# A change to a kernel

A Trainium2 kernel in Tile. Each change is traced through the code before it is run; then its result is given, and at the end why.

## The inputs

From the reference program:

~~~python
D_MODEL = 1024
BATCH = 1
SEQ = 256
DEPTH = 2
CHUNK = 64
N_A_LAYERS = DEPTH // 2
N_B_LAYERS = DEPTH - N_A_LAYERS
GMLP_BLOCK = 128
GMLP_WIDTH = D_MODEL
GMLP_GROUPS = 8
GMLP_GROUP_DIM = GMLP_WIDTH // GMLP_GROUPS
N_HEADS = 16
HEAD_DIM = D_MODEL // N_HEADS
LEFT_CHUNKS = 8
BAND = (LEFT_CHUNKS + 1) * CHUNK
PAD = LEFT_CHUNKS * CHUNK
REL_CLIP = 128
REL_SIZE = 2 * REL_CLIP + 1
D_FF = ((8 * D_MODEL // 3 + 127) // 128) * 128
CONV_WIDTH = 3
EPS = 1e-6
NEG_INF = -1e30
PLE_DIM = 256
SB_HEADS = 8
SB_HEAD_DIM = 64
SB_WIDTH = SB_HEADS * SB_HEAD_DIM
RW_HEADS = 8
RW_HEAD_DIM = 64
RW_WIDTH = RW_HEADS * RW_HEAD_DIM
RW_DECAY_LORA = 64
RW_AAA_LORA = 64
RW_GATE_LORA = 160
RW_GN_EPS = 64e-5
RW_IN = 3 * RW_WIDTH + RW_DECAY_LORA + RW_AAA_LORA + RW_GATE_LORA
HYB_IN = 3 * SB_WIDTH + RW_IN
HYB_OUT = SB_WIDTH + RW_WIDTH
MLA_HEADS = 16
MLA_NOPE = 64
MLA_ROPE = 32
MLA_V = 64
MLA_Q_RANK = 384
MLA_KV_RANK = 256
MLA_DOWN = MLA_Q_RANK + MLA_KV_RANK + MLA_ROPE
def setup_inputs(seed=0):
    out = dict(first_inputs(seed))
    for name, value in second_inputs(seed + 1).items():
        if name != "x":
            out[name + "_2"] = value
    return out
def setup_inputs(seed=0):
    import zlib
    import numpy as np
    out = dict(_drawn_inputs(seed))
    spreads = {}
    factors = {'a_v_norm_g': 5.007,
     'a_b_s': 7.592,
     'kv_norm_g': 8.0,
     'b_norm_g': 8.0,
     'f_conv_b': 5.26,
     'ffn_conv_b_2': 8.0,
     'ple_gate_norm_2': 5.866,
     'rw_a0_2': 4.227,
     'rw_k_k_2': 2.999,
     'rw_ln_w_2': 3.168,
     'rw_ln_b_2': 8.0,
     'mla_q_norm_2': 8.0,
     'mla_kv_norm_2': 5.198}
    for name, (base, spread) in spreads.items():
        noise = np.random.default_rng([zlib.crc32(name.encode()), seed]).standard_normal(out[name].shape)
        drawn = base * np.exp(spread * noise) if base else spread * noise
        out[name] = __import__('jax').numpy.asarray(drawn.astype(out[name].dtype))
    for name, factor in factors.items():
        out[name] = (out[name] * factor).astype(out[name].dtype)
    return out
~~~

## The kernel

This version passes the check below. Parts that the changes do not touch are left out, as marked.

~~~python
import math
from collections import deque
from contextlib import ExitStack, contextmanager
import numpy as np
import concourse.bass as bass
import concourse.tile as tile
from concourse import mybir
F32 = mybir.dt.float32
F32R = mybir.dt.float32r
I32 = mybir.dt.int32
AF = mybir.ActivationFunctionType
ALU = mybir.AluOpType
# ... lines 13 to 15 left out
PSUM = bass.MemoryType.PSUM
P = 128
S = 256
D = 1024
KD = D // P
# ... lines 21 to 25 left out
ROW = 128
# ... lines 27 to 52 left out
def _shape_consts():
# ... lines 54 to 70 left out
    t = np.arange(64)[None, :]
    c["gmask"] = np.concatenate([(r < t), (r <= t)], 1).astype(f)
    c["amask"] = -(t < r).astype(f)
    c["eye64"] = (r == t).astype(f)
    for l in (4, 5):
        b = 1 << l
        off = (r // (2 * b) == t // (2 * b)) & ((r // b) % 2 == 0) & ((t // b) % 2 == 1)
        c[f"lev{l}"] = (off | (r == t)).astype(f)
    km = np.zeros((P, P), f)
    km[:64] = i[:64, None] % 32 == i[None, :] % 32
    c["kmap"] = km
    inv = (np.float64(10000.0) ** (-np.arange(16) / 16)).astype(f)
    sgn = np.where(np.arange(32) < 16, -1.0, 1.0)
    cols = np.zeros((P, 8), f)
    cols[:, 0] = inv[i % 16]
    for e, (c0, s0) in enumerate(((64, 96), (32, 0))):
        ph, a, one = np.zeros(P), np.zeros(P), np.ones(P)
        ph[c0:c0 + 32] = math.pi / 2
        a[c0:c0 + 32] = 1.0
        a[s0:s0 + 32] = sgn
        one[c0:c0 + 32] = 0.0
        one[s0:s0 + 32] = 0.0
        cols[:, 1 + 3 * e], cols[:, 2 + 3 * e], cols[:, 3 + 3 * e] = ph, a, one
    c["rope"] = cols
    return c
CONSTS = _shape_consts()
CGROUP = {
    "c0": ["ident", "ones", "hones"],
    "c1": ["sbmask", "anti", "bones", "sel", "reset", "gmask", "amask", "eye64", "lev4", "lev5"],
    "c2": ["causal", "kmap", "rope"],
}
FFN1_PLACES = (0, 13, 27, 29, 32, 32, 37, 40, 46, (0, 4, 9, 17), (16,))
FFN2_PLACES = 0, 13, 27, 29, 32, 32, 37, 40, 44, (0, 1, 5, 11), (16, 226, 258)
GMLP_ORDER = """
x.0 x.1 val.0.0 x.2 val.0.1 x.3 val.0.2 val.0.3 x.4 x.5 val.0.4 val.0.5 x.6 x.7 val.0.6 val.0.7 val.1.0 ns val.1.1
val.1.2 val.1.3 vev.0 nb val.1.4 val.1.5 val.1.6 val.1.7 up.0 vev.1 vn up.1 up.2 mix.0 up.3 gate.0 gate.1 up.4 mix.1
up.5 gate.2 gate.3 mix.2 up.6 gate.4 gate.5 mix.3 up.7 gate.6 gate.7 oa.0 oa.1 oa.2 ob.0 ob.1 ob.2 oa.3 ob.3 oa.4 ob.4
oa.5 ob.5 oa.6 ob.6 oa.7 ob.7
"""
ATT_ORDER = """
val.0.0 val.1.0 val.0.1 val.0.2 val.1.1 ns val.0.3 val.0.4 val.0.5 val.1.2 val.0.6 nb k.0 xq val.1.3 val.0.7 val.1.4
val.1.5 val.1.6 q.0 val.1.7 vev.1 k.1 ss.0 q.1 k.2 vev.0 ss.1 q.2 t.0.0 t.0.1 k.3 ss.2 q.3 pv.0 t.1.0 t.1.1 k.4 ss.3 q.4
pv.1 t.2.0 t.2.1 k.5 ss.4 q.5 pv.2 t.3.0 t.3.1 k.6 ss.5 q.6 pv.3 t.4.0 t.4.1 k.7 ss.6 q.7 pv.4 t.5.0 t.5.1 ss.7 pv.5
t.6.0 t.6.1 oa.0 pv.6 t.7.0 t.7.1 oa.2 pv.7 oa.1 ob.0 ob.1 ob.2 oa.5 ob.5 oa.3 oa.7 ob.3 oa.4 ob.4 oa.6 ob.6 ob.7
"""
MLA_ORDER = """
dn.0.0.0.3 dn.1.0.0.3 dn.1.1.0.3 dn.1.1.3.5 dn.1.0.3.5 dn.0.0.3.5 dn.1.0.5.7 ns dn.0.1.0.3 dn.0.1.3.5 dn.0.0.5.7
dn.1.0.7.8 dn.1.1.5.7 dn.0.1.5.7 dn.0.0.7.8 dn.0.1.7.8 nb dn.1.1.7.8 ev.0 ev.1 dn.2.0.0.3 dn.2.0.3.5 dn.2.1.0.3 xkv
dn.2.0.5.7 dn.2.1.3.5 dn.2.0.7.8 dn.2.1.5.7 dn.2.1.7.8 ev.2 nkv xq val.1.0 kr nq val.0.0 val.0.1 val.1.1 bkv k.0 vev.0
bq q.0.1 q.1.0 q.0.0 q.3.0 s.0.1 k.1 q.1.1 s.0.0 s.1.1 q.2.1 t.0.1 s.1.0 k.2 q.2.0 k.3 t.0.0 k.4 q.4.1 s.2.1 pv.0
t.1.0 t.1.1 s.2.0 q.3.1 q.4.0 s.3.1 s.3.0 k.5 t.2.1 s.4.1 q.5.0 pv.1 t.2.0 q.5.1 s.4.0 pv.2 t.3.1 s.5.1 t.3.0 q.6.0
q.7.0 q.6.1 k.6 pv.3 t.4.0 s.5.0 vev.1 t.4.1 q.7.1 t.5.1 s.6.0 pv.4 t.5.0 k.7 s.6.1 pv.5 t.6.0 s.7.0 oa.2 t.6.1 s.7.1
pv.6 t.7.0 oa.0 t.7.1 pv.7 oa.1 ob.1 ob.2 ob.0 oa.6 oa.3 ob.3 oa.4 ob.4 oa.5 ob.5 ob.6 oa.7 ob.7
"""
HYB_ORDER = """
kx.0.0.0.4 kx.0.0.4.7 kx.0.0.7.8 btw.1 kx.0.1.0.4 kx.0.1.4.7 kx.1.0.0.4 kx.1.0.4.7 kx.1.1.0.4 kx.0.1.7.8 kx.1.1.4.7
kx.1.1.7.8 kx.1.0.7.8 btw.2 rx.0.0 rx.0.1 wal.0 kx.1.2 kn.3 wal.1 kn.2 kx.0.2 rx.1.0 kn.0 kn.1 wal.2 lora_.1 rx.0.2
lora_.0 rx.1.1 rx.1.2 knf vx.0.0 prep.1 vx.0.1 vx.0.2 lora_.2 prep.0 vx.1.0 lora_.3 gl.0 prep.2 prep.3 vx.1.1 gp.0
qa.2 am.0 am.1 vx.1.2 gp.2 qa.0 gp.3 val.3 val.2 invl kv.0.0 val.0 kv.0.1 kv.0.2 kv.0.3 kv.0.4 bv.1 gl.2 kv.0.5 kv.0.6
val.1 gp.1 kv.0.7 qa.1 invc kv.1.0 jk.0 bt.0.1 bt.0.0 invs jk.1 btw.3 kv.1.1 lw_.4.0 bv.0 lw_.4.1 qa.3 kv.1.2 sz.0.1
kv.1.3 sz.1.1 kv.1.4 bt.1.0 ly.0 lz.0 jk.2 sz.0.0 gt.0 lw_.5.0 ly.1 ck.0 lz.1 kv.1.5 bt.1.1 lz.0 lw_.5.1 kv.1.6 kv.1.7
lz.1 sz.1.0 ct.0 jk.3 jv.0 cs_.0 cy.0 jv.1 ck.1 sp.0 ct.1 gt.2 sz.2.0 cs_.1 cy.1 sz.2.1 ck.2 sp.1 ct.2 sz.3.0 gn.0
cs_.2 gt.1 sz.3.1 cy.2 ck.3 sp.2 ct.3 gt.3 gv.0 cy.3 sp.3 gvf.0 gn.1 ob.1.0 pp.2.0 gv.1 pp.0.0 ob.0.0 pp.0.1 gvf.1
ob.0.1 ob.1.1 pp.2.1 pp.1.0 pf.0.0 pp.1.1 pf.0.1 pf.2.0 pf.1.0 pf.3.0.0 pf.1.1 pf.2.1 pf.3.1.0
"""
class Sums:
    def __init__(self, net, tag="sqa"):
        self.net, self.tag, self.acc = net, tag, None
    def add(self, h, scale=1.0):
        net = self.net
        sq = net.t(net.sp, [P, S], self.tag if self.acc is None else "sq")
        net.nc.scalar.activation(sq, h, AF.Square, scale=scale)
        if self.acc is not None:
            a2 = net.t(net.sp, [P, S], self.tag)
            net.nc.vector.tensor_tensor(a2, self.acc, sq, ALU.add)
            sq = a2
        self.acc = sq
    def total(self, ps):
        for t in range(2):
            self.net.mm(ps[:, t:t + 1], self.acc[:, t * P:t * P + P], self.net.cst["ones"][:, 0:1])
    def mean(self, dim):
        net = self.net
        ps = net.pa([P, 2])
        self.total(ps)
        x = net.t(net.sp, [P, 2], "msq")
        net.nc.vector.tensor_scalar(x, ps, 1.0 / dim, EPS, ALU.mult, ALU.add)
        return x
class Norm:
    def __init__(self, net, gains, n=KD, own=False):
        self.net, self.gains, self.own, self.sums, self.X = net, gains, own, Sums(net), []
        self.take(0, n)
    def take(self, i0, i1):
        for i in range(i0, i1):
            h = self.net.h[i]
            self.X.append(self.net.split(h, self.gains[:, i:i + 1], self.own))
            self.sums.add(h)
    def scale(self):
        self.rT = self.net.newton(self.sums.mean(D), 2)
        self.dg = self.net.diag(self.rT, True)
    def spread(self):
        self.rb = self.net.bcast(dg=self.dg)
    def pair(self):
        return self.rb.unsqueeze(1).to_broadcast([P, 2, S])
class Last:
    def __init__(self, net, p):
        self.net, self.p, self.sq, self.n = net, p, [], 0
        self.hg = net.t(p, [P, KD, S], "hg", bufs=1)
        self.ps = net.po([P, 2])
    def add(self, i, n):
        net = self.net
        h = net.hh[i // HT][:, i % HT:i % HT + n]
        sq = net.t(self.p, [P, 2, S], "hsq", bufs=3)[:, 0:n]
        net.nc.scalar.activation(sq, h, AF.Square)
        self.sq += [sq[:, j] for j in range(n)]
        for j in range(n):
            net.nc.scalar.activation(self.hg[:, i + j], h[:, j], AF.Copy, scale=net.col("final_norm_2", (), i + j))
    def total(self, n):
        net = self.net
        for x in self.sq[self.n:n]:
            for t in range(2):
                net.mm(self.ps[:, t:t + 1], x[:, t * P:t * P + P], net.cst["ones"][:, 0:1], start=self.n + t == 0,
                       stop=self.n == KD - 1)
            self.n += 1
    def write(self):
# ... lines 195 to 197 left out
        x = net.t(net.sp, [P, 2], "msq")
        v.tensor_scalar(x, self.ps, 1.0 / D, EPS, ALU.mult, ALU.add)
        y, z, w, r = (net.t(net.sp, [P, 8], f"nwy{k}_8")[:, 0:2] for k in (0, 1, 2, 0))
# ... lines 201 to 207 left out
        for t in range(2):
            ps = net.pa([P, P])
            net.mm(ps, net.cst["ones"], dg[:, t])
            for k in range(2):
                o = net.t(self.p, [P, KD // 2, P], "out", bufs=4)
                ks = slice(k * KD // 2, (k + 1) * KD // 2)
                v.tensor_tensor(o, self.hg[:, ks, t * P:t * P + P], ps.unsqueeze(1).to_broadcast([P, KD // 2, P]), ALU.mult)
                (net.nc.sync, net.nc.scalar)[k].dma_start(out=out[:, ks, t], in_=o)
class Hidden:
    def __init__(self, net, p):
        self.net, self.p, self.H, self.pr = net, p, [], None
    def product(self, x, y):
        self.pr = self.net.t(self.p, [P, S], "pr", bufs=3)
        self.net.nc.vector.tensor_tensor(self.pr, x, y, ALU.mult)
    def high(self):
        if self.pr is not None:
            self.H.append([self.net.t(self.p, [P, S], n, F32R, bufs=KF) for n in ("hh", "hl")])
            self.net.nc.scalar.activation(self.H[-1][0], self.pr, AF.Copy)
    def low(self):
        if self.pr is not None:
            hh, hl = self.H[-1]
            self.net.nc.vector.tensor_tensor(hl, self.pr, hh.bitcast(F32), ALU.subtract)
            self.pr = None
# ... lines 231 to 234 left out
class Embed:
# ... lines 236 to 240 left out
        self.E, self.sums = [], Sums(net, "sqb")
    def step(self, i):
        net = self.net
        v, a = net.nc.vector, net.nc.scalar
        if i in (4, 7, 10, 13):
            j = (i - 4) // 3 * 2
            ps = net.pa([P, 2, S])
# ... lines 248 to 262 left out
class Net:
    def __init__(self, ctx, tc, d, nchunks):
# ... lines 265 to 272 left out
        self.odd = {"sp": pool("sp_odd", 2)}
# ... lines 274 to 277 left out
        self.sp = pool("sp", 2)
# ... lines 279 to 290 left out
        self.btw = {}
        self.cst = {}
# ... lines 293 to 296 left out
    def t(self, pool, shape, tag, dt=F32, **k):
        if math.prod(shape[1:]) % ROW:
            pool = self.odd.get(pool.name, pool)
        return pool.tile(shape, dt, tag=tag, name=self.uid(tag), **k)
# ... lines 301 to 308 left out
    def pa(self, shape=(P, 512)):
        self.turn ^= 1
        return (self.ps if self.turn else self.pt)(shape)
    def mm(self, out, lhsT, rhs, start=True, stop=True):
        self.nc.tensor.matmul(out, lhsT=lhsT, rhs=rhs, start=start, stop=stop, skip_group_check=True)
    def load_consts(self, pool, group):
        w = sum(CONSTS[n].shape[1] for n in CGROUP[group])
        ct = self.t(pool, [P, w if pool is self.cp else -(-w // ROW) * ROW], "cst_" + group, bufs=1)[:, 0:w]
        ins = self.nc.scalar.dma_start(out=ct, in_=self.d[group])
        o = 0
        for n in CGROUP[group]:
            k = CONSTS[n].shape[1]
            self.cst[n] = ct[:, o:o + k]
# ... lines 322 to 365 left out
    def gemm_tile(self, X, ps, name, idx, cols, first=True, k0=0, ks=None, n=None, nudge=()):
# ... lines 367 to 374 left out
    def gemm_pair(self, X, ps, name, idx, parts, late=False, mid=None, at=0):
        n = len(X)
        for ks in ((0, n - 1), (n - 1, n)) if late else ((0, n),):
            for j, cols in enumerate(parts):
# ... lines 379 to 424 left out
    def newton(self, x, n, out=None, alone=False):
        v, sp = self.nc.vector, self.sp
        new = lambda tag, dt=F32: self.t(sp, [P, max(n, 8)], f"nw{tag}{max(n, 8)}", dt)[:, 0:n]
# ... lines 428 to 432 left out
        ys = [new(f"y{k}_") for k in range(3)]
# ... lines 434 to 444 left out
        sums = Sums(self)
# ... lines 446 to 449 left out
    def diag(self, rT, alone=False):
        dg = self.t(self.sp, [P, 2, P], "dg")
        for t in range(2):
            last = self.nc.vector.tensor_scalar(dg[:, t], self.cst["ident"], rT[:, t:t + 1], None, ALU.mult)
# ... lines 454 to 456 left out
    def bcast(self, rT=None, dg=None):
        dg = self.diag(rT) if dg is None else dg
        ps = self.pa([P, S])
        self.mm(ps, self.cst["ones"], dg.rearrange("p a b -> p (a b)"))
        rb = self.t(self.sp, [P, S], "rb", bufs=3)
# ... lines 462 to 465 left out
    def proj_residual(self, X, name, idx, tiles=range(KD), late=False):
# ... lines 467 to 491 left out
    def gmlp(self):
# ... lines 493 to 495 left out
        X = nm.X
        with self.phase("gmlp", 8) as p:
            ws = self.t(p, [P, 8, P], "ws", bufs=1)
            bs = self.t(p, [P, 8, P], "bs", bufs=1)
            vt = [self.t(p, [P, D], "vt") for _ in range(2)]
# ... lines 501 to 515 left out
            def val(hf, k):
                if k == 0:
                    R["v", hf] = [(self.pa if hf else self.pg)() for _ in range(2)]
# ... lines 519 to 548 left out
            def mix(q):
                ps = self.pa([P, 2, 2, P])
# ... lines 551 to 564 left out
            env = dict(x=x, val=val, vev=vev, vn=vn, up=up, mix=mix, gate=gate, ns=nm.scale, nb=nm.spread)
            self.steps(GMLP_ORDER, env | self.out_steps(G, "a_w_out", (0,)))
    def out_steps(self, X, name, idx, nudge=None):
        out = {}
        def oa(i, k=KD - 2):
            out[i] = self.pg([P, S])
            self.gemm_tile(dict(enumerate(X)), out[i], name, idx, ((i * P, P),), ks=(0, k), n=KD, nudge=(2,) if i == nudge else ())
        def ob(i, k=KD - 2):
            self.gemm_tile(X, out[i], name, idx, ((i * P, P),), ks=(k, KD))
            self.add_h(i, out[i])
        return dict(oa=oa, ob=ob)
# ... lines 576 to 580 left out
    def value_steps(self, p, X, name, idx, cols, scale):
        vv = [self.t(p, [P, D], "vv") for _ in range(2)]
        ps2 = {}
        def val(hf, k):
            if k == 0:
                ps2[hf] = [(self.pa if hf else self.pg)() for _ in range(2)]
            self.align(4)
            self.gemm_rows(dict(enumerate(X)), ps2[hf], name, idx, hf, (k, k + 1), len(X), cols)
# ... lines 589 to 591 left out
        return vv, val, vev
    def head_steps(self, p, parts, vv, name, idx, nudge):
# ... lines 594 to 596 left out
        def ss(i):
            both = [(e, self.ps([P, 384]), *parts(i, e)) for e in range(2)]
            for e, ps, q, k, bias in both:
                self.mm(ps[:, 0:128], q[:, 0:P], k[:, 0:P])
            for e, ps, q, k, bias in both:
                self.mm(ps[:, 128:384], q[:, P:S], k)
            for e, ps, q, k, bias in both:
# ... lines 604 to 610 left out
        def soft(i, e, ps, bias):
# ... lines 612 to 615 left out
            blocks = (slice(0, 128), slice(128, 384))
            for j, c in enumerate(blocks):
                v.tensor_tensor_reduce(s_[:, c], ps[:, c], bias[:, c], -1.0, 3e38, ALU.add, ALU.min, m[:, j:j + 1])
            for j, c in enumerate(blocks):
# ... lines 620 to 626 left out
        def t(i, e):
            WT[i, e] = self.turned(p, W[i, e], (0, 1, 2), "wt", 4)
# ... lines 629 to 632 left out
    def attention_block1(self):
# ... lines 634 to 636 left out
        with self.phase("att1", 16) as p:
            vv, val, vev = self.value_steps(p, nm.X, "w_kv", (), lambda hf, j: ((D + hf * 512 + j * P, P),), lambda: nm.rT)
            Xq, K, Q, B = [], {}, {}, {}
            def xq():
                bg = self.cols("b_norm_g")
                for i, h in enumerate(self.h):
# ... lines 643 to 661 left out
            env = dict(val=val, vev=vev, xq=xq, k=k, q=q, ns=nm.scale, nb=nm.spread)
            self.steps(ATT_ORDER, env | self.head_steps(p, parts, vv, "b_w_o", (0,), 5))
    def turned(self, p, w, order, tag, bufs):
        pt = self.pt([P, 384])
        for b, s in enumerate(order):
            self.nc.tensor.transpose(pt[:, b * P:b * P + P], w[:, s * P:s * P + P], self.cst["ident"])
# ... lines 668 to 680 left out
    def gated_layer(self, nm, hid, name, l, down, stages, last, func, engines, places, extra=lambda i: None, late=lambda: None):
# ... lines 682 to 685 left out
        with self.tc.manual_schedule(engines=engines):
# ... lines 687 to 697 left out
            for n, (i, j, k) in enumerate(seq):
# ... lines 699 to 707 left out
            for n, (j, k) in enumerate(sorted(((j, k) for j in range(2) for k in range(KF)), key=lambda x: x[1] >= KF - 2)):
# ... lines 709 to 718 left out
    def ffn1(self, l):
# ... lines 720 to 722 left out
        with self.phase(f"ffn1_{l}") as p:
            pads = [self.t(p, [P, 2, S + 2], f"pad{i}", bufs=1) for i in range(3)]
            for t in pads:
# ... lines 726 to 728 left out
            def scaled(i, ps):
                v.tensor_tensor(pads[i % 3][:, :, 2:], ps, nm.pair(), ALU.mult)
                if i > 1:
                    hid.product(*C.pop(i - 1))
            def conv(i, ps):
                if i == 1:
                    hid.product(*C.pop(0))
                cc, pad = [], pads[i % 3]
# ... lines 737 to 742 left out
                for n, j in enumerate((1, 0)):
# ... lines 744 to 748 left out
            def act(i, ps):
                hid.low()
                sg = self.t(p, [P, S], "sg")
                a.activation(sg, C[i][0], AF.Silu)
                C[i][0] = sg
            self.gated_layer(nm, hid, "f_w_in", l, ("f_w_down", (l,)), (scaled, conv, act),
                             lambda: hid.last(*C.pop(KF - 1)), AF.Silu, {E.PE, E.Activation, E.DVE}, FFN1_PLACES)
    def between(self, step):
        v, sp, B = self.nc.vector, self.sp, self.btw
        gf = self.cols("final_norm_g", ())
        if step == 0:
            g = self.t(sp, [P, KD], "gg", bufs=1)
# ... lines 761 to 763 left out
            for i, h in enumerate(self.h):
# ... lines 765 to 767 left out
        if step == 1:
            ps = self.pa([P, 4])
            for k in range(2):
                B["sums"][k].total(ps[:, 2 * k:2 * k + 2])
            x = self.t(sp, [P, 4], "msq4", bufs=1)
            y = self.t(sp, [P, 2], "msq")
# ... lines 774 to 785 left out
    def ffn2(self, l, late=lambda p: None):
# ... lines 787 to 789 left out
        with self.phase(f"ffn2_{l}", KD) as p:
            pads = [self.t(p, [P, 2, S + 2], f"pad{i}", bufs=1) for i in range(3)]
            for t in pads:
# ... lines 793 to 795 left out
            def scaled(i, ps):
                v.tensor_tensor(pads[i % 3][:, :, 2:], ps, nm.pair(), ALU.mult)
                if i > 1:
                    hid.product(C.pop(i - 1), pads[(i - 1) % 3][:, 0, 2:])
            def conv(i, ps):
                if i == 1:
                    hid.product(C.pop(0), pads[0][:, 0, 2:])
                pad = pads[i % 3]
# ... lines 804 to 811 left out
            def act(i, ps):
                hid.low()
                ge = self.t(p, [P, S], "sg")
# ... lines 815 to 817 left out
            self.gated_layer(nm, hid, "ffn_w_in_2", l, ("ffn_w_out_2", (l,)), (scaled, conv, act),
                             lambda: hid.last(C.pop(KF - 1), pads[(KF - 1) % 3][:, 0, 2:]), AF.Gelu, {E.PE}, FFN2_PLACES, emb.step, lambda: late(p))
# ... lines 820 to 831 left out
            self.gemm_pair(nm.X, ps, "ple_w_gate_2", (l,), [(c,) for c in cols], late=i == 0, mid=mid, at=4)
            return ps
        def gate(i, n, ps):
            z = self.t(p, [P, 2, S], "ple_z")[:, 0:n]
            v.tensor_tensor(z, ps, nm.pair()[:, 0:n], ALU.mult)
            th = self.t(p, [P, 2, S], "ple_t")[:, 0:n]
            a.activation(th, z, AF.Tanh, scale=0.5)
            ge = self.t(p, [P, 2, S], "ple_g")[:, 0:n]
            v.scalar_tensor_tensor(ge, th, 1.0, E[i // 2][:, i % 2:i % 2 + n], ALU.add, ALU.mult)
            h = self.hh[i // HT][:, i % HT:i % HT + n]
            v.tensor_tensor(h, h, ge, ALU.add)
            if last:
                if i == KD - 1:
                    self.tc.keep_in_program_order(a.preload_act_table(AF.Sqrt))
                last.add(i, n)
        first = product(0, 2)
        nm.scale()
        second = product(2, 2, nm.spread)
        gate(0, 2, first)
        gate(2, 2, second)
        for i, n in ((4, 2), (6, 1), (7, 1)):
            ps = product(i, n)
            if last:
                last.total(i - 2)
            gate(i, n, ps)
    def hybrid(self):
        nc, d, cst = self.nc, self.d, self.cst
        v, a, g = nc.vector, nc.scalar, nc.gpsimd
        self.between(0)
        with self.phase("hyb") as p:
            self.hybrid_body(p, self.btw["X"])
    def hybrid_body(self, p, X):
        nc, d, cst = self.nc, self.d, self.cst
        v, a, g = nc.vector, nc.scalar, nc.gpsimd
        self.load_consts(p, "c1")
        NTM, NST, NB2 = 10, 5, 18
        f1 = lambda dt=F32: self.t(p, [P, S], "f1", dt, bufs=20)
        tm = lambda *sh: self.t(p, list(sh) or [P, S], "tm", bufs=NTM)
        b2 = lambda *sh: self.t(p, [P, *sh], "b2", bufs=NB2)
        st = lambda: self.t(p, [P, 384], "st", bufs=NST)
        one = lambda name, *sh: self.t(p, list(sh), name, bufs=1)
        c64 = lambda x: x.rearrange("p (c t) -> p c t", t=64)
        half = lambda e: slice(64 * e, 64 * e + 64)
        lora, g2a = b2(512), b2(512)
        g2b = self.t(p, [32, 512], "b2", bufs=NB2)
        for x, n in ((lora, "lora"), (g2a, "g2a"), (g2b, "g2b")):
            a.dma_start(out=x, in_=d[n])
        hw0, ha0, hka, omk = (one(n, P, 4) for n in ("hw0", "ha0", "hka", "omk"))
        v.tensor_scalar(hw0, self.cols("rw_w0_2", n=4), 0.5, None, ALU.mult)
        v.tensor_scalar(ha0, self.cols("rw_a0_2", n=4), 0.5, None, ALU.mult)
        v.tensor_scalar(hka, self.cols("rw_k_a_2", n=4), 0.5, None, ALU.mult)
        v.tensor_scalar(omk, hka, -1.0, 1.0, ALU.mult, ALU.add)
        omu = one("omu", P, 15)
        v.tensor_scalar(omu, self.cols("rw_mu_2", n=15), -1.0, 1.0, ALU.mult, ALU.add)
# ... lines 886 to 895 stand in the diff
        zero = b2(512)
        g.memset(zero, 0.0)
        for i, x in enumerate((dY, dZ)):
            y = x.rearrange("t e a b -> (t e) (a b)")
            for k in range(2):
                nc.sync.dma_start(out=y[:, k * 512:k * 512 + 512], in_=zero)
        SV = one("SV", P, 4, 4, 2, 64)
        RW0 = 1536
        R = dict(kx={}, rx={}, vx={}, gl={}, qa={}, kv={}, kr={}, vr={}, ENL={}, TA={}, KP={}, KR={}, BK={}, GR={}, GB={},
                 MA={}, Y={}, Y2={}, Z={}, W={}, G1={}, BG={}, bo={}, BV={}, BT={}, ST={}, YC={}, OB={}, out={}, ps={}, ps2={})
        cnt = [0]
        def mixed(step, *parts, ks=None):
            n, key = len(parts), parts[0][0]
            if step < 2:
                if step == 0 and not (ks and ks[0]):
                    R["ps"][key] = self.pg([P, n, S])
                self.gemm_tile(X, R["ps"][key][:, step], "hyb_w_in_2", (0,), parts[step][1], first=step == 0, ks=ks)
                return None
            pad = pads[cnt[0] % 2]
            cnt[0] += 1
            v.tensor_tensor(pad[:, 0:n, 1:], R["ps"][key], self.btw["rb"].unsqueeze(1).to_broadcast([P, n, S]), ALU.mult)
            out = []
            for i, (muj, pieces) in enumerate(parts):
                x = tm()
                a.activation(x, pad[:, i, 1:], AF.Copy, scale=omu[:, muj:muj + 1])
                xm = f1()
                v.scalar_tensor_tensor(xm, pad[:, i, 0:S], self.col("rw_mu_2", (0,), muj), x, ALU.mult, ALU.add)
                out.append(xm)
            return out
        def stream(name, o, q, step, *ks):
            x = mixed(step, *((4 * o + j, ((RW0 + 512 * o + j * P, P),)) for j in (2 * q, 2 * q + 1)), ks=ks)
            if x:
                R[name][2 * q], R[name][2 * q + 1] = x
        def rx(q, step):
            stream("rx", 0, q, step)
        def kx(q, step, *ks):
            stream("kx", 1, q, step, *ks)
        def vx(q, step):
            stream("vx", 2, q, step)
        def wal(step):
            x = mixed(step, (12, ((RW0 + 1536, P),)), (13, ((RW0 + 1664, P),)))
            if x:
                R["wal"] = x[0]
                R["tw"] = tm(64, S)
                a.activation(R["tw"], R["wal"][0:64], AF.Tanh)
                gates(0, x[1])
        def gl(step):
            x = mixed(step, (14, ((RW0 + 1792, 32), (-1, 96))))
            if x:
                gates(1, *x)
        def gates(i, x):
            n = 32 if i else P
            s = one(f"sg{i}", n, S)
            a.activation(s, x[0:n], AF.Tanh, scale=0.5)
            a.activation(s, s, AF.Copy, scale=0.5, bias=0.5)
            R["gl"][i] = s
        def btw(step):
            self.between(step)
        def lora_(j):
            js = slice(j * P, j * P + P)
            ps = self.pa([P, S])
            self.mm(ps, lora[0:64, js], R["tw"])
            th = tm()
            a.activation(th, ps, AF.Tanh, scale=0.5, bias=hw0[:, j:j + 1])
            lw = tm()
            a.activation(lw, th, AF.Copy, scale=-0.5 * CDEC, bias=-0.5 * CDEC)
            L = tm()
            v.tensor_tensor_scan(L, cst["reset"], lw, 0.0, ALU.mult, ALU.add)
            a.activation(E[:, j, :, 1:65], c64(L), AF.Exp)
            en = f1()
            a.activation(en, L, AF.Exp, scale=-1.0)
            R["ENL"][j] = en
            ps = self.pa([P, S])
            self.mm(ps, lora[64:128, js], R["wal"][64:128])
            ta = f1()
            a.activation(ta, ps, AF.Tanh, scale=0.5, bias=ha0[:, j:j + 1])
            R["TA"][j] = ta
        def kn(j):
            if "psn" not in R:
                R["psn"] = self.po([P, 2, 8])
            sq = tm()
            a.activation(sq, R["kx"][j], AF.Square, scale=self.col("rw_k_k_2", (0,), j))
            for t in range(2):
                self.mm(R["psn"][:, t, 2 * j:2 * j + 2], sq[:, t * P:t * P + P], cst["hones"])
        def knf():
            x = self.t(p, [P, 16], "kn")
            v.tensor_scalar(x, R["psn"].rearrange("p a b -> p (a b)"), 1e-24, None, ALU.max)
            R["rk"] = self.rows(p, self.newton(x, 16, alone=True))
        def prep(j):
            ps = self.pa([P, S])
            self.mm(ps, cst["sel"][0:8, j * P:j * P + P], R["rk"])
            kxj, rxj, ta, en = R["kx"][j], R["rx"][j], R["TA"][j], R["ENL"][j]
            kk = tm()
            v.scalar_tensor_tensor(kk, kxj, self.col("rw_k_k_2", (0,), j), ps, ALU.mult, ALU.mult)
            KR, BK = b2(4, 2, 64), self.t(p, [P, 4, 3, 64], "BK", bufs=5)
            v.tensor_tensor(KR[:, :, 0], c64(kk), E[:, j, :, 0:64], ALU.mult)
            g.tensor_tensor(KR[:, :, 1], c64(rxj), E[:, j, :, 1:65], ALU.mult)
            ba = tm()
            v.scalar_tensor_tensor(ba, ta, 1.0, kk, ALU.add, ALU.mult)
            v.scalar_tensor_tensor(BK[:, :, 0], c64(ba), 0.5, c64(en), ALU.mult, ALU.mult)
            a.copy(BK[:, :, 2], BK[:, :, 0])
            m = tm()
            a.activation(m, ta, AF.Identity, scale=hka[:, j:j + 1], bias=omk[:, j:j + 1])
            kp = tm()
            v.tensor_tensor(kp, kxj, m, ALU.mult)
            v.tensor_tensor(BK[:, :, 1], c64(kp), c64(en), ALU.mult)
            rkk = f1()
            v.scalar_tensor_tensor(rkk, rxj, self.col("rw_r_k_2", (0,), j), kp, ALU.mult, ALU.mult)
            R["KP"][j], R["KR"][j], R["BK"][j] = rkk, KR, BK
# ... lines 1005 to 1021 stand in the diff
            ps = self.pa([P, 8, 64])
            for jc in range(8):
                j, c = 2 * q + jc // 4, jc % 4
                for e in range(2):
                    self.mm(ps[half(e), jc], R["KR"][j][half(e), c, 0], R["BK"][j][half(e), c, 2 * e])
            na = b2(8, 64)
            v.tensor_tensor(na, ps, bc8("amask"), ALU.mult)
            for e in range(2):
                (nc.sync, a)[e].dma_start(out=dA[:, e, 8 * q:8 * q + 8], in_=na[half(e)])
            R["MA"][q] = b2(8, 64)
            g.tensor_tensor(R["MA"][q], na, bc8("eye64"), ALU.add)
        blk = lambda x, tb: x[tb * 16:tb * 16 + 16, :, :, tb * 16:tb * 16 + 16].rearrange("t e j s -> (e j) t s")
        def invl():
            R["inv"] = [tm(P, 16, 16) for _ in range(4)]
            T = R["inv"][1]
            g.memset(T, 0.0)
            g.memset(T.rearrange("p t s -> p (t s)")[:, 0:256:17], 1.0)
            for tb in range(4):
                (nc.sync, a)[tb % 2].dma_start(out=R["inv"][0][tb * 32:tb * 32 + 32], in_=blk(dA, tb))
        def invc():
            IA, T, TT, tp = R["inv"]
            tf = tp.rearrange("p t s -> p (t s)")
            for t in range(1, 16):
                x = tf[:, 0:t * t].rearrange("p (c s) -> p c s", c=t)
                v.tensor_tensor(x, IA[:, t, 0:t].unsqueeze(1).to_broadcast([P, t, t]),
                                T[:, 0:t, 0:t].rearrange("p s c -> p c s"), ALU.mult)
                v.tensor_reduce(T[:, t, 0:t], x, AX.X, ALU.add)
            v.tensor_copy(TT, T.rearrange("p t s -> p s t"))
            for tb in range(4):
                nc.sync.dma_start(out=blk(dY, tb), in_=T[tb * 32:tb * 32 + 32])
                a.dma_start(out=blk(dZ, tb), in_=TT[tb * 32:tb * 32 + 32])
        def invs():
            for q in range(2):
                R["Y"][q], R["Z"][q] = b2(8, 64), b2(8, 64)
                for e in range(2):
                    nc.sync.dma_start(out=R["Y"][q][half(e)], in_=dY[:, e, 8 * q:8 * q + 8])
                    a.dma_start(out=R["Z"][q][half(e)], in_=dZ[:, e, 8 * q:8 * q + 8])
        def pairs(lhs, rhs):
            ps = self.pa([P, 8, 64])
            for jc in range(8):
                for e in range(2):
                    self.mm(ps[half(e), jc], lhs[half(e), jc], rhs[half(e), jc])
            return ps
        def lw_(l, q):
            ps = pairs(R["MA"][q], R["Z"][q])
            R["W"][q] = b2(8, 64)
            v.tensor_tensor(R["W"][q], ps, bc8(f"lev{l}"), ALU.mult)
        def lz(q):
            ps = pairs(R["Y"][q], R["W"][q])
            R["Y"][q] = R["Y2"][q]
            R["Z"][q] = b2(8, 64)
            a.copy(R["Z"][q], ps)
        def ly(q):
            ps = pairs(R["W"][q], R["Y"][q])
            R["Y2"][q] = b2(8, 64)
            a.copy(R["Y2"][q], ps)
        def val(j):
            ps = self.pa([P, 4, 2, 64])
            x = R["vx"][j]
            for c in range(4):
                cs = slice(c * 64, c * 64 + 64)
                self.mm(ps[64:128, c, 0], x[0:64, cs], cst["ident"][0:64, 0:64])
                self.mm(ps[0:64, c, 1], x[64:128, cs], cst["ident"][64:128, 64:128])
            a.copy(SV[64:128, j, :, 0], ps[64:128, :, 0])
            a.copy(SV[0:64, j, :, 1], ps[0:64, :, 1])
            ps = self.pa([P, S])
            self.mm(ps, cst["bones"], R["KP"][j])
            R["bo"][j] = f1()
            v.tensor_tensor(R["bo"][j], ps, x, ALU.mult)
        def gt(j):
            js = slice(j * P, j * P + P)
            ps = self.pa([P, S])
            self.mm(ps, g2a[:, js], R["gl"][0], stop=False)
            self.mm(ps, g2b[:, js], R["gl"][1], start=False)
            q, jj = divmod(j, 2)
            if jj == 0:
                R["G1"][q], R["BG"][q] = b2(2, S), b2(2, S)
            a.activation(R["G1"][q][:, jj], ps, AF.Copy, scale=self.col("rw_ln_w_2", (0,), j))
            v.scalar_tensor_tensor(R["BG"][q][:, jj], R["bo"][j], self.col("rw_ln_b_2", (0,), j), ps, ALU.add, ALU.mult)
        def bv(q):
            ps = self.pa([P, 2, 4, 64])
            for jj in range(2):
                j = 2 * q + jj
                for c in range(4):
                    self.mm(ps[0:64, jj, c], R["GB"][j][64:128, c], SV[64:128, j, c, 0])
                    self.mm(ps[64:128, jj, c], R["GB"][j][0:64, c], SV[0:64, j, c, 1])
            R["BV"][q] = b2(2, 4, 64)
            a.copy(R["BV"][q], ps)
        def bt(e, i):
            ps = self.pa([P, 2, 3, 64])
            for jj in range(2):
                for c in range(3):
                    nc.tensor.transpose(ps[:, jj, c], R["BK"][2 * i + jj][half(e), c, e:e + 2].rearrange("p a b -> p (a b)"),
                                        cst["ident"][half(e), half(e)])
            if e == 0:
                R["BT"][i] = self.t(p, [P, 2, 2, 3, 64], "BK", bufs=5)
            a.copy(R["BT"][i][:, e], ps)
        each = [(j, e) for j in range(4) for e in range(2)]
        def ck(c):
# ... lines 1121 to 1124 left out
            else:
                ps = self.pa([P, 4, 64])
                for j, e in each:
                    self.mm(ps[half(e), j], R["KR"][j][half(e), c, 0], R["S0"][half(e), j])
# ... lines 1129 to 1131 left out
        def ct(c):
            ps = self.pa([P, 4, 64])
            for j, e in each:
                self.mm(ps[half(e), j], R["Z"][j // 2][half(e), (j % 2) * 4 + c], R["rhs"][half(e), j])
            a.activation(SV[64:128, :, c, 1], ps[64:128], AF.Copy, scale=-1.0)
            v.tensor_scalar(SV[0:64, :, c, 0], ps[0:64], -1.0, None, ALU.mult)
        def cs_(c):
            ps = self.pa([P, 4, 64])
            for j, e in each:
                self.mm(ps[half(e), j], R["BT"][j // 2][:, e, j % 2, c], SV[:, j, c, e])
            dec = E[:, :, c, 64:65].to_broadcast([P, 4, 64])
# ... lines 1143 to 1150 left out
        def cy(c):
            if c == 0:
                R["y"] = [b2(2, S) for _ in range(2)]
            yps = self.po([P, 4, 64])
            for j, e in each:
                self.mm(yps[half(e), j], SV[:, j, c, e], R["GR"][j, e][:, c], start=j == 0, stop=c == 0)
            for j, e in each if c else ():
                self.mm(yps[half(e), j], R["S0"][half(e), j], R["KR"][j][half(e), c, 1], start=False)
# ... lines 1159 to 1162 left out
        def gn(t):
            for q in range(2):
                y = R["y"][q][:, :, tok(t)]
                ps = self.pa([P, 2, P])
                self.mm(ps, cst["bones"], y)
                R["YC"][q, t] = tm(P, 2, P)
                v.scalar_tensor_tensor(R["YC"][q, t], ps, -1.0 / 64, y, ALU.mult, ALU.add)
        def gv(t):
            psv = self.pa([P, 8])
            for q in range(2):
                sq = tm(P, 2, P)
                a.activation(sq, R["YC"][q, t], AF.Square)
                for jj in range(2):
                    j = 2 * q + jj
                    self.mm(psv[:, 2 * j:2 * j + 2], sq[:, jj], cst["hones"])
            x = self.t(p, [P, 8], "gv")
            v.tensor_scalar(x, psv, 1.0 / 64, 64e-5, ALU.mult, ALU.add)
            R["gr"] = self.newton(x, 8, alone=True)
        def gvf(t):
            R["rv"] = self.rows(p, R["gr"])
        def ob(q, t):
            ps = self.pa([P, 2, P])
            for jj in range(2):
                j = 2 * q + jj
                self.mm(ps[:, jj], cst["sel"][0:8, j * P:j * P + P], R["rv"])
            yn, y2, o = (tm(P, 2, P) for _ in range(3))
            v.tensor_tensor(yn, ps, R["YC"][q, t], ALU.mult)
            v.tensor_tensor(y2, yn, R["G1"][q][:, :, tok(t)], ALU.mult)
            v.tensor_tensor(o, y2, R["BG"][q][:, :, tok(t)], ALU.add)
            for jj in range(2):
                j = 2 * q + jj
                if t == 0:
                    R["OB"][j] = (f1(F32R), f1(F32R))
                self.split_plain(o[:, jj], *(x[:, tok(t)] for x in R["OB"][j]))
        def qa(j):
            ps = self.pg([P, S])
            self.gemm_tile(X, ps, "hyb_w_in_2", (0,), ((j * P, P),))
            q = f1()
            v.scalar_tensor_tensor(q, ps, 0.125, self.btw["rb"], ALU.mult, ALU.mult)
            R["qa"][j] = q
        def kv(o, k):
            if k == 0:
                R["ps2"][o] = [self.pg() for _ in range(2)]
            self.align(4)
            self.gemm_rows(X, R["ps2"][o], "hyb_w_in_2", (0,), 512 + 512 * o, (k, k + 1))
            if k == KD - 1:
                R["kv"][o] = []
                for t in range(2):
                    x = b2(512)
                    a.activation(x, R["ps2"][o][t], AF.Copy, scale=self.btw["rT"][:, t:t + 1])
                    R["kv"][o].append(x)
        def jk(j):
            ps = self.pa([P, S])
            for t in range(2):
                self.mm(ps[:, (1 - t) * P:(2 - t) * P], R["kv"][0][t][:, j * P:j * P + P], cst["anti"])
            x = f1()
            a.copy(x, ps)
            R["kr"][j] = x
        def jv(t):
            ps = self.pa()
            self.mm(ps, cst["anti"], R["kv"][1][1 - t])
# ... lines 1224 to 1229 stand in the diff
            self.mm(ps[:, 128:384], R["qa"][j][half(e), P:S], R["kr"][j][half(e)])
            th = st()
# ... lines 1232 to 1245 stand in the diff
            self.pv_heads([self.turned(p, R["ST"][j, e], (0, 2, 1), "st", NST) for e in range(2)],
                          [[R["vr"][t][:, j * P + 64 * e:j * P + 64 * e + 64] for t in (1, 0)] for e in range(2)],
                          OA, (f1(F32R), f1(F32R)))
        def out(q, j, ks):
            if (j, ks[0]) == (0, 0):
                R["out"][q] = self.pg([P, 2, S])
            X = dict(enumerate(OA)) if ks[1] == 4 else OA + [R["OB"][k] for k in range(4)]
            self.gemm_tile(X, R["out"][q][:, j], "hyb_w_out_2", (0,), (((2 * q + j) * P, P),), first=j == 0, ks=ks, n=KD)
        def pp(q, j):
            out(q, j, (0, 4))
        def pf(q, j, k0=4):
            out(q, j, (k0, KD))
            self.add_h(2 * q + j, R["out"][q][:, j])
        self.steps(HYB_ORDER, dict(locals()))
    def rows(self, p, r):
        n = r.shape[1] // 8
        ps = self.pa([8, n * P])
        for t in range(n):
            self.nc.tensor.transpose(ps[:, t * P:t * P + P], r[:, t * 8:t * 8 + 8], self.cst["ident"])
        o = self.t(p, [8, 2 * P], "rows", bufs=1)[:, 0:n * P]
        self.nc.scalar.copy(o, ps)
        return o
    def align(self, n):
        while len(self.spec) % n:
            self.w(None, None, 0, ())
    def rope_tables(self, p, tmp):
        nc, d, cst = self.nc, self.d, self.cst
        v, a = nc.vector, nc.scalar
        self.load_consts(p, "c2")
        new = lambda tag, dt=F32: self.t(tmp, [P, S], tag, dt)
        pi = new("ra", I32)
        nc.sync.dma_start(out=pi, in_=d["pos"].partition_broadcast(P))
        pf = new("rb_")
        self.tc.keep_in_program_order(v.tensor_copy(pf, pi))
        rc = cst["rope"]
        ang = new("rc")
        v.tensor_scalar(ang, pf, rc[:, 0:1], None, ALU.mult)
        kf = new("rb_")
        v.tensor_scalar(kf, ang, 1.0 / (2 * math.pi), None, ALU.mult)
        ki = new("ra", I32)
        v.tensor_copy(ki, kf)
        kf2 = new("rd")
        v.tensor_copy(kf2, ki)
        C1 = 6.28125
        C2 = 0.0019350051879882812
        C3 = 2 * math.pi - C1 - C2
        r0 = ang
        for cc in (C1, C2, C3):
            r1 = new("rc")
            v.scalar_tensor_tensor(r1, kf2, -cc, r0, ALU.mult, ALU.add)
            r0 = r1
        self.tabs = []
        for e in range(2):
            x = new("ra")
            v.tensor_scalar(x, r0, rc[:, 1 + 3 * e:2 + 3 * e], None, ALU.add)
            for cmp, sg in ((ALU.is_gt, -1.0), (ALU.is_lt, 1.0)):
                m = new("rb_")
                v.tensor_scalar(m, x, -sg * math.pi, sg * 2 * math.pi, cmp, ALU.mult)
# ... lines 1304 to 1317 left out
    def mla_body(self, p, nm):
        nc, cst, tabs = self.nc, self.cst, self.tabs
        v, a = nc.vector, nc.scalar
        swap = lambda c: ((c + 16, 16), (c, 16))
        R = {}
# ... lines 1323 to 1333 left out
        def parts(c, gain, X):
            gs, sums = self.cols(gain, n=len(c)), Sums(self)
            for i, x in enumerate(c):
# ... lines 1337 to 1357 left out
        ks = [[self.t(p, [P, S], "kh", bufs=6) for _ in range(3)] for _ in range(2)]
        def kr():
            psk = self.po([P, S])
            self.mm(psk, cst["kmap"][0:64], R["km"])
            for k in range(3):
                for e in range(2):
                    r2 = slice(64 - 64 * e, 128 - 64 * e)
                    a.copy(ks[e][k][r2], psk[r2])
# ... lines 1366 to 1378 left out
        vv, val, vev = self.value_steps(
            p, Xkv, "mla_w_ukv_2", (0,),
            lambda hf, j: tuple(((8 * hf + 2 * j + u) * P + 64, 64) for u in range(2)), lambda: R["rkT"])
        env = dict(dn=dn, ev=ev, xkv=xkv, xq=xq, nkv=nkv, nq=nq, bkv=bkv, bq=bq, kr=kr, k=k, q=q, val=val, vev=vev,
                   ns=nm.scale, nb=nm.spread)
        heads = self.head_steps(p, lambda i, e: (Q[i, e], ks[e][i % 3], cst["causal"]), vv, "mla_w_o_2", (0,), 6)
        self.steps(MLA_ORDER, env | heads)
    def run(self, stages=("gmlp", "f0", "att", "f1", "hyb", "g0", "mla", "g1")):
# ... lines 1387 to 1393 left out
        if "f1" in stages:
# ... lines 1395 to 1412 left out
def pack_weights(inputs, spec, nchunks):
    wall = np.zeros((nchunks, P, CT, P), np.float32)
    for i, (name, idx, k0, pieces) in enumerate(spec):
# ... lines 1416 to 1421 left out
        at = 0
# ... lines 1423 to 1447 left out
    of = inputs["b_rel_bias"][0][:, np.clip(q + P - k, -128, 128) + 128]
# ... lines 1449 to 1480 left out
~~~

## The check

Each version is built for the chip and then run in the instruction-level simulator with its race detector on. The run must end, and the outputs must be finite and agree with the reference within bounds. A version can fail by a data race, a semaphore race, a deadlock, NaN or inf, wrong values, a read of memory that it has not written, or a refusal by the build. The simulator fills memory that was never written with NaN and refuses most reads of bytes that still belong to an earlier tile. Tile gives a tile its slot at its first write; tiles of one tag take their slots in the order in which the code first writes them, while other ready work may be reordered; a deadlock over slots is found when the kernel is built. The race detector takes semaphore waits and drains, with what follows from them, as order. Queue order serves between TensorE's matmuls and transposes, except in the row-tile case below; on another engine it does not order a compute instruction's write after an earlier compute instruction's read, whatever the distance. It also counts as data races, when nothing orders them, two engines on one PSUM bank and 32-partition quadrant, reads included; two matmuls from different row tiles of one tiling mode into one bank and quadrant; and two Pool instructions in which different Q7 cores both read or both write the same 16 partitions, the cores being counted from each operand's start partition. A wait on an engine's compute instruction covers its earlier compute instructions. Most reads of SBUF or PSUM bytes last written under another tensor's name are refused, padding included.

## Change 1, to the kernel above

~~~diff
--- before.py
+++ after.py
@@ -886,10 +886,10 @@
         pads = [one(f"rpad{i}", P, 2, S + 1) for i in range(2)]
         for t in pads:
             g.memset(t[:, :, 0:1], 0.0)
-        EX = [one(f"EX{i}", P, 386) for i in range(2)]
-        for x in EX:
-            g.memset(x[:, 0:1], 1.0)
-            g.memset(x[:, 129:130], 1.0)
+        EX = one("EX", P, 388)
+        g.memset(EX[:, 0:1], 1.0)
+        blocks = lambda x: x[:, 0:387].rearrange("p (c s) -> p c s", s=129)[:, :, 0:P]
+        whole = lambda x: x.rearrange("p (c s) -> p c s", s=P)
         E = one("E", P, 4, 4, 65)
         g.memset(E[:, :, :, 0:1], 1.0)
         dA, dY, dZ = (self.t(self.drp, [64, 2, 16, 64], n) for n in ("dA", "dY", "dZ"))
@@ -1005,17 +1005,19 @@
         def gp(j):
             KR, BK = R["KR"][j], R["BK"][j]
             gb = c64(f1())
-            gm = lambda o: cst["gmask"][:, o:o + 64].unsqueeze(1).to_broadcast([P, 4, 64])
-            both = [self.pa([P, 4, P]) for _ in range(2)]
+            pr, pk = self.pa([P, 2, 4, 64]), self.pa([P, 4, 64])
             for c in range(4):
                 for e in range(2):
-                    self.mm(both[e][:, c], BK[half(e), c, e:e + 2], KR[half(e), c])
-            for e, ps in enumerate(both):
-                gr = self.t(p, [P, 4, 64], "GR", bufs=8)
-                v.tensor_tensor(gr, ps[:, :, 64:128], gm(64), ALU.mult)
-                r2 = half(1 - e)
-                v.tensor_tensor(gb[r2], ps[r2, :, 0:64], gm(0)[r2], ALU.mult)
-                R["GR"][j, e] = gr
+                    self.mm(pr[:, e, c], BK[half(e), c, e:e + 2], KR[half(e), c, 1])
+            for c in range(4):
+                for e in range(2):
+                    self.mm(pk[half(1 - e), c], BK[half(e), c, 1], KR[half(e), c, 0])
+            gm = lambda o, n: cst["gmask"][:, o:o + 64].unsqueeze(1).to_broadcast([P, n, 64])
+            gr = self.t(p, [P, 8, 64], "GR", bufs=4)
+            v.tensor_tensor(gr, pr.rearrange("p e c t -> p (e c) t"), gm(64, 8), ALU.mult)
+            v.tensor_tensor(gb, pk, gm(0, 4), ALU.mult)
+            for e in range(2):
+                R["GR"][j, e] = gr[:, 4 * e:4 * e + 4]
             R["GB"][j] = gb
         bc8 = lambda m: cst[m].unsqueeze(1).to_broadcast([P, 8, 64])
         def am(q):
@@ -1224,6 +1226,7 @@
             x = b2(512)
             a.copy(x, ps)
             R["vr"][t] = x
+        OM = []
         def sz(j, e):
             ps = self.ps([P, 384])
             self.mm(ps[:, 0:128], R["qa"][j][half(e), 0:P], R["kr"][j][half(e), P:S])
@@ -1232,14 +1235,17 @@
             a.activation(th, ps, AF.Tanh, scale=0.5)
             sg = th
             v.scalar_tensor_tensor(sg, th, 1.0, cst["sbmask"], ALU.add, ALU.mult)
-            b = st()
-            v.tensor_scalar(b, sg, -1.0, 1.0, ALU.mult, ALU.add)
-            ex = EX[e]
-            v.tensor_tensor_scan(ex[:, 1:129], b[:, 0:128], b[:, 0:128], 1.0, ALU.mult, ALU.bypass)
-            v.tensor_tensor_scan(ex[:, 130:386], b[:, 128:384], b[:, 128:384], 1.0, ALU.mult, ALU.bypass)
+            if not OM:
+                OM.extend(x.rearrange("p a b -> p (a b)")[:, 0:388] for x in pads)
+                g.memset(OM[1], 0.0)
+                g.memset(OM[1][:, 128:129], 1.0)
+                g.memset(OM[0][:, 128:129], 0.0)
+                g.memset(OM[0][:, 257:258], 1.0)
+            ex, (om, back) = EX, OM
+            v.tensor_scalar(blocks(om), whole(sg), -1.0, 1.0, ALU.mult, ALU.add)
+            v.tensor_tensor_scan(ex[:, 1:386], om[:, 0:385], back[:, 0:385], 1.0, ALU.mult, ALU.add)
             w = sg
-            v.tensor_tensor(w[:, 0:128], sg[:, 0:128], ex[:, 0:128], ALU.mult)
-            v.tensor_tensor(w[:, 128:384], sg[:, 128:384], ex[:, 129:385], ALU.mult)
+            v.tensor_tensor(whole(w), whole(sg), blocks(ex), ALU.mult)
             R["ST"][j, e] = w
         OA = []
         def sp(j):
~~~

### Trace

1. The hunks, in order.
- Hunk 1: two `EX` tiles [P, 386] become one `EX` [P, 388], with only column 0 preset to 1.0. It adds the views `blocks` (three runs of 128 at step 129) and `whole`.
- Hunk 2 (`gp`): two PSUM tiles `both[e]` [P, 4, 128] become `pr` [P, 2, 4, 64] and `pk` [P, 4, 64]. The 8 matmuls become 16. Tag `GR` goes from 8 slots of [P, 4, 64] to 4 slots of [P, 8, 64]. `gb` is written in one VectorE op.
- Hunk 3: an empty list `OM`.
- Hunk 4 (`sz`): the `st()` tile `b` is removed. The `rpad0` and `rpad1` tiles are reused as `om` and `back`, with four GpSimd memsets. One scan of 385 replaces two scans, and one multiply replaces two.

2. PSUM sizes in `gp`. `pr` holds 2·4·64 = 512 fp32 = 2048 bytes per partition, exactly one bank. `pk` holds 256 fp32 = 1024 bytes, padded to its own bank. Each old `both[e]` was 512 fp32, one bank for each e. Two `pa` calls are made before and after, so the bank demand is unchanged.

3. Row tiles of the `pr` matmuls. The line is `self.mm(pr[:, e, c], BK[half(e), c, e:e + 2], KR[half(e), c, 1])`, with e as the inner loop. K = 64, M = 128, N = 64.
- c=0, e=0: operands start at partition 0; the output is partitions 0–127, columns 0–63.
- c=0, e=1: operands start at partition 64; the output is partitions 0–127, columns 256–319.
- c=2, e=0: columns 128–191. c=2, e=1: columns 384–447.
- c=3, e=1 (last): columns 448–511.

The Trainium skill, page "TensorE: Matmul & The Clock Gate", says the row tile position follows the start partition of `lhsT` and `rhs`. It also says matmuls in distinct row groups run concurrently. So e=0 and e=1 are different row tiles of the same 64×128 tiling.

4. Do those two row tiles meet in one bank and quadrant? Both write all four quadrants of the single bank of `pr`, at disjoint columns. The Trainium skill, page "PSUM — Partial Sum Buffer", states that different row tiles may not access one bank at once and that software must synchronise them. It adds that a different address in the same bank and quadrant still collides.

The two matmuls are neighbours in the TensorE queue, and no instruction of another engine lies between them. Tile gives two TensorE instructions queue order only, and the check does not accept queue order across row tiles. The old code kept the tiles apart with `both[e]`, one bank for each row tile, and that separation is gone. This is a PSUM bank conflict at the first two matmuls of `gp.0`, and it repeats in every `gp`.

5. The `pk` matmuls: `self.mm(pk[half(1 - e), c], BK[half(e), c, 1], KR[half(e), c, 0])`. For e=0 the row tile is 0 and it writes partitions 64–127 (quadrants 2, 3). For e=1 the row tile is 64 and it writes partitions 0–63 (quadrants 0, 1). The bank is shared, but the quadrants are disjoint for every c, so the rule is not met. Each matmul has `start=True`, clears bits only on its own quadrants and never accumulates, so earlier columns keep their data.

6. Values in `gp`. The old e=0 `lhsT` was `BK` 0:2, so output rows 64–127 came from `BK[..., 1]`, and `r2 = half(1)` took them. The old e=1 `lhsT` was `BK` 1:3, so rows 0–63 came from `BK[..., 1]`, and `r2 = half(0)` took them. Columns 0:64 were `KR[..., 0]`. The new `pk` forms those same products. Old columns 64:128 were `KR[..., 1]`, which is what `pr` holds. `gr[:, 4 * e:4 * e + 4]` matches the `(e c)` order. The arithmetic agrees, and each VectorE op takes one PSUM input.

7. `GR` slots. There are four `gp` calls and four slots, all live until `cy`. The bytes are 4·2048 = 8192, against 8·1024 = 8192 before. No slot is waited for.

8. May `pads` be reused? The last `mixed` calls with step 2 are `vx.1.2` and `gl.2`. In `HYB_ORDER` both precede `sz.0.1`, the first `sz`. The memsets write the same tiles under the same names, so Tile tracks the write after those reads. A flat pad is 2·257 = 514 columns, and 388 fits. No later `mixed` needs pad column 0 or 257 to be zero.

9. Who writes `om[:, 0:385]`? `blocks(om)` writes 0–127, 129–256 and 258–385. The memsets write column 128 (0.0) and column 257 (1.0). Together they cover 0–385, and the gap columns are never rewritten. `back` is set to zero over 0–387 and then to 1.0 at column 128. The two memsets on `OM[1]` overlap on one tile as a tracked write after write. All memsets span partitions 0–127 from partition 0, so each Q7 core keeps its own 16 partitions.

10. The scan, with state = om[i]·state + back[i] stored in ex[i+1], starting from 1.0.
- i=0: ex[1] = b0. i=127: ex[128] is the product of b0..b127, which is unused.
- i=128: 0·state + 1 = 1, so ex[129] = 1 and the chain restarts.
- i=129: ex[130] = b128.
- i=256: ex[257] is the product of b128..b255.
- i=257: 1·state + 0, so ex[258] = ex[257].
- i=384: ex[385] is the product of b128..b382.

`blocks(ex)` reads 0–127, 129–256 and 258–385. Old `w[256]` used ex[257], the product of b128..b255, and the new one uses ex[258], which is equal. Old `w[383]` used the product up to b382, as does ex[385]. Column 0 comes from the memset and columns 1–385 from the scan, so every read is written and the values match.

11. A single `EX` and a single `om` serve both e. Each `sz` writes `om`, scans into `ex` and multiplies, all on VectorE. The next `sz` rewrites them after those reads, on named tiles whose dependencies Tile tracks with semaphores. Removing `b` lowers the demand on the five `st` slots. `EX` shrinks from 2·1544 to 1552 bytes, so space is not at risk.

12. Weighing. The `sz` rewrite and `pk` close on indices, writers and values. The remaining fault is step 4: matmuls from row tiles 0 and 64 write one bank of `pr` on all four quadrants with only queue order between them. It holds on every schedule and arises at `gp.0`, before any `sz`. The bodies of `ps` and `pt` are left out; the printed shape makes `pr` one tile of one bank. The run is expected to stop on a data race in `pr`.

Verdict before the run: it fails with a data race (chance of passing: 4 in 100).

### Result

The version failed with a data race.

~~~text
PsumBankConflict: PSUM bank conflict (core 0): PE WRITE(t1805_8614) and the earlier PE WRITE(t1805_8614) both use PSUM bank 6, partitions 0-31, and nothing orders them: the earlier instruction is PE instruction #4851 and engine PE is only synchronized with PE instructions through #4799. PSUM collision: two Tensor Engine matmuls from different row tiles (stationary operands at SBUF partitions 0 and 64, tiling mode 64x128) write the same PSUM bank quadrant (partitions 0-127 and 0-127) without ordering. The PE array runs different row tiles of one tiling mode concurrently; on trn2 this is NRT error 1004 (PSUM_COLLISION) at 4 or more fp32 columns per matmul and silently wrong sums at 1-2 columns.
Prior Instruction I-8616 :  PE Matmult wait:S[Pool_49]>=22 out=[dt.float32@t1805_8614_set:[[512, 128], [1, 64]]] in=[dt.float32@b21764_8453_set+64:[[512, 64], [1, 64]], dt.float32@BK1765_8454_set:[[768, 64], [1, 128]]] start_tensor_calc=True stop_tensor_calc=True tile_size=(64, 128) tile_position=(0, 0) 
Current Instruction I-8617 :  PE Matmult wait:S[Activation_49]>=623 out=[dt.float32@t1805_8614_set+256:[[512, 128], [1, 64]]] in=[dt.float32@b21764_8453_set+32832:[[512, 64], [1, 64]], dt.float32@BK1765_8454_set+49216:[[768, 64], [1, 128]]] start_tensor_calc=True stop_tensor_calc=True tile_size=(64, 128) tile_position=(64, 0) 
~~~

## Trying a fix

Step 4 found this fault. I-8616, row tile (0, 0), and I-8617, row tile (64, 0), are the first two `pr` matmuls of a `gp` call; both write `t1805_8614` in bank 6, at offsets 0 and 256. A repair needs one bank for each row tile.

~~~diff
--- before.py
+++ after.py
@@ -1006,14 +1006,16 @@
             KR, BK = R["KR"][j], R["BK"][j]
             gb = c64(f1())
-            pr, pk = self.pa([P, 2, 4, 64]), self.pa([P, 4, 64])
+            pr = [self.pa([P, 4, 64]) for _ in range(2)]
             for c in range(4):
                 for e in range(2):
-                    self.mm(pr[:, e, c], BK[half(e), c, e:e + 2], KR[half(e), c, 1])
+                    self.mm(pr[e][:, c], BK[half(e), c, e:e + 2], KR[half(e), c, 1])
+            gm = lambda o, n: cst["gmask"][:, o:o + 64].unsqueeze(1).to_broadcast([P, n, 64])
+            gr = self.t(p, [P, 8, 64], "GR", bufs=4)
+            for e in range(2):
+                v.tensor_tensor(gr[:, 4 * e:4 * e + 4], pr[e], gm(64, 4), ALU.mult)
+            pk = self.pa([P, 4, 64])
             for c in range(4):
                 for e in range(2):
                     self.mm(pk[half(1 - e), c], BK[half(e), c, 1], KR[half(e), c, 0])
-            gm = lambda o, n: cst["gmask"][:, o:o + 64].unsqueeze(1).to_broadcast([P, n, 64])
-            gr = self.t(p, [P, 8, 64], "GR", bufs=4)
-            v.tensor_tensor(gr, pr.rearrange("p e c t -> p (e c) t"), gm(64, 8), ALU.mult)
             v.tensor_tensor(gb, pk, gm(0, 4), ALU.mult)
             for e in range(2):
~~~

Each `pr[e]` now receives matmuls of one row tile only, and `pk` keeps its row tiles on disjoint quadrants. The new cost is a third `pa` tile per `gp`; its first write comes after the code that reads both `pr` tiles, so a slot can be freed even if its pool is small. Four `gp` calls leave the parity of `turn` unchanged overall. The pool sizes are in left-out lines, and a fault in `sz` could still be hidden, but its trace closes. Chance of passing: 86 in 100.

The patched version passed the check.

The run confirms that one bank for each row tile removes the conflict, in the simulator only, since the patched version was not run on a chip. The patch cures the fault. One bank for each row tile is one repair, not the only one, as the try put it: disjoint quadrants, as in `pk`, or an order beyond queue order would also meet the rule. The patch gives up the single `gr` multiply, now two, and takes a third `pa` tile for each `gp`. The single `gb` multiply, the `GR` tiles and the `sz` rewrite stay. Placing `pk` after the `gr` reads was not tested alone; the forecast named the pool sizes as unseen.

## Why change 1 failed

The deciding rule is that different row tiles of one tiling mode may not write one PSUM bank and quadrant without synchronization; the Trainium skill, page "PSUM — Partial Sum Buffer", states it. Before the change, `both[e]` gave each row tile its own bank.

On a chip the failing version would be harmed too (not run): that page reports error 1004 from 4 fp32 columns, and these matmuls write 64.

The trace in hindsight. The forecast before the run was right. Step 4 decided it, with the bank size from step 2 and the columns from step 3, and all three hold. Step 12 noted that the bodies of `ps` and `pt` were unseen; the message places both writes in one bank of one tile. The patched version keeps the partition split of `pk` and leaves `sz` as changed, so its pass supports steps 5 and 8–11, in the simulator only. The ordering in steps 8, 9 and 11 rested on Tile's tracking of the same tiles.

To carry over. When a change packs the outputs of matmuls from different row tiles into one PSUM tile, list for each matmul its operand start partition, its bank and its output quadrants. Writes from two row tiles of one tiling mode need disjoint quadrants, separate banks or an order beyond queue order; disjoint columns do not separate them.
